# A change to a kernel

A Trainium2 kernel in raw Bass. Each change is traced through the code before it is run; then its result is given, and at the end why.

## The inputs

From the reference program:

~~~python
D_MODEL = 1024
BATCH = 1
SEQ = 512
DEPTH = 2
N_META = 16
POOL_WIDTH = D_MODEL // 2
POOL_WINDOWS = (2, 4, 8, 16)
POOL_GROUPS = len(POOL_WINDOWS)
POOL_GROUP_DIM = POOL_WIDTH // POOL_GROUPS
N_HEADS = 8
QK_NOPE_DIM = 64
QK_ROPE_DIM = 32
QK_HEAD_DIM = QK_NOPE_DIM + QK_ROPE_DIM
V_HEAD_DIM = 64
MLA_WIDTH = N_HEADS * V_HEAD_DIM
KV_LORA_RANK = 256
Q_LORA_RANK = 768
ROPE_THETA = 10000.0
NORM_EPS = 1e-6
Q_BLOCK = 128
MASK_VALUE = -1e30
IN_SPLITS = (POOL_WIDTH, POOL_WIDTH, Q_LORA_RANK, KV_LORA_RANK, QK_ROPE_DIM, MLA_WIDTH, D_MODEL, D_MODEL)
D_IN = sum(IN_SPLITS)
IN_SPLIT_POINTS = tuple(int(v) for v in np.cumsum(IN_SPLITS)[:-1])
DEPTH_2 = 1
N_ATTN_HEADS = 8
SUB_HEAD_DIM = 64
V_HEAD_DIM_2 = 2 * SUB_HEAD_DIM
ATTN_WIDTH = N_ATTN_HEADS * V_HEAD_DIM_2
LAMBDA_BASE = 0.8
LAMBDA_AMP = 0.6
LAMBDA_RATE = 0.3
LRU_WIDTH = 1024
LRU_BLOCKS = 8
LRU_BLOCK_DIM = LRU_WIDTH // LRU_BLOCKS
CONV_WIDTH = 4
CONV_PAD_LEFT = (CONV_WIDTH - 1) // 2
LRU_C = 8.0
def setup_inputs(seed=0):
    out = dict(first_inputs(seed))
    for name, value in second_inputs(seed + 1).items():
        if name != "x":
            out[name + "_2"] = value
    return out
def setup_inputs(seed=0):
    import zlib
    import numpy as np
    out = dict(_drawn_inputs(seed))
    spreads = {}
    factors = {'norm_gain': 3.384,
     'pool_scale': 7.432,
     'q_a_norm_gain': 8.0,
     'kv_a_norm_gain': 8.0,
     'q_norm_gain': 8.0,
     'k_norm_gain': 8.0,
     'b_gates_2': 47.126,
     'q_norm_gain_2': 24.272,
     'k_norm_gain_2': 12.934,
     'attn_subln_gain_2': 109.695,
     'lru_ba_2': 200.0,
     'lru_bi_2': 200.0,
     'norm2_gain_2': 9.779,
     'b_group_router_2': 34.634,
     'b_expert_router_2': 44.8,
     'norm1_gain_2': 3.254,
     'lambda_q1_2': 6.163,
     'lambda_k1_2': 5.797,
     'lambda_k2_2': 5.626,
     'conv_w_2': 27.728,
     'conv_b_2': 64.0,
     'lru_wa_2': 45.512,
     'lru_wi_2': 43.408,
     'lru_lambda_2': 41.824,
     'w_lru_o_2': 8.0}
    for name, (base, spread) in spreads.items():
        noise = np.random.default_rng([zlib.crc32(name.encode()), seed]).standard_normal(out[name].shape)
        drawn = base * np.exp(spread * noise) if base else spread * noise
        out[name] = __import__('jax').numpy.asarray(drawn.astype(out[name].dtype))
    for name, factor in factors.items():
        out[name] = (out[name] * factor).astype(out[name].dtype)
    return out
~~~

## The kernel

This version passes the check below. Parts that the changes do not touch are left out, as marked.

~~~python
import math
from contextlib import ExitStack
import numpy as np
import concourse.bass as bass
from concourse import mybir
from concourse.alu_op_type import AluOpType as ALU
F32 = mybir.dt.float32
I32 = mybir.dt.int32
F32R = mybir.dt.float32r
U32 = mybir.dt.uint32
ACT = mybir.ActivationFunctionType
AX = mybir.AxisListType
P = 128
D = 1024
# ... lines 15 to 20 left out
HEADS = 8
SPAN = 32
NOPE, ROPE, VD = 64, 32, 64
QK = NOPE + ROPE
QR, KVR = 768, 256
QC, KC = QR // P, KVR // P
# ... lines 27 to 32 left out
PAD = 16
LV = 22
C_U, C_Z, C_Q, C_ROPE, C_ZM, C_GP, C_GM = 0, 512, 1024, 2048, 2080, 2592, 3616
# ... lines 36 to 41 stand in the diff
SLOT_F = 4096
LOW = 2 * SLOT_F
# ... lines 44 to 48 left out
K_IOTA = K_LT + P
K_TOKEN = K_IOTA + P
K_FIRST = K_TOKEN + 4
K_ONES = K_FIRST + 16
OVER = 7
K_NTH = K_ONES + 48
K_OE = K_NTH + OVER
K_OT = K_OE + 48
K_END = K_OT + 48
S = SEQ
QT = S // P
# ... lines 60 to 62 left out
G2 = 14
DIRS = 2
# ... lines 65 to 70 stand in the diff
def constants():
    t = np.zeros((P, K_END), np.float32)
# ... lines 73 to 105 left out
class Counts:
# ... lines 107 to 111 left out
        self.layer, self.before = None, {}
    def mark(self, sem, label=None, by=1):
        if self.layer == 0:
            self.before.setdefault(sem.name, self.value.get(sem.name, 0))
        self.value[sem.name] = self.value.get(sem.name, 0) + by
        if label is not None:
            assert (sem.name, label, self.layer) not in self.marks, label
            self.marks[sem.name, label, self.layer] = (self.inside and self.inside[0], self.value[sem.name])
# ... lines 120 to 138 left out
    def at(self, sem, label, back=0):
        if self.known is None:
            return 1
        marks = self.known.marks
        if self.layer is not None and back and self.layer == 0:
            return self.known.before[sem.name]
        if self.layer is not None and (sem.name, label, self.layer) in marks:
            return marks[sem.name, label, self.layer - back][1]
        key = (sem.name, label, None)
        loop, v = marks[key if key in marks else (sem.name, label, LAYERS - 1)]
        return self._value(sem.name, loop, v, back)
# ... lines 150 to 158 left out
def program(nc, a, out, known=None, debug=None):
    n = Counts(known)
    mark, at, now = n.mark, n.at, n.now
    with ExitStack() as ctx:
        def sb(name, shape, dt=F32):
            return ctx.enter_context(nc.sbuf_tensor(name, shape, dt))
# ... lines 165 to 168 left out
        def sem(name):
            return ctx.enter_context(nc.semaphore(name))
# ... lines 171 to 183 left out
        trig, trig_split = sb_split("trig", [P, 2, T])
# ... lines 185 to 195 left out
        router = sb("router", [P, DC, GROUPS + EXPERTS])
        router_bias = sb("router_bias", [P, GROUPS + EXPERTS])
        logits = sb("logits", [P, QT, GROUPS + EXPERTS])
# ... lines 199 to 211 stand in the diff
        probs = [flat[:, i * T:(i + 1) * T] for i in range(3)]
        probsT = [flat[:, 3 * T + i * NT * P:3 * T + (i + 1) * NT * P].rearrange("p (j q) -> p j q", j=NT)
# ... lines 214 to 220 left out
        qkf = qk[:, :, :].rearrange("p c t -> p (c t)")
# ... lines 222 to 273 left out
        padf = upad[:, :, :].rearrange("p c t -> p (c t)")
# ... lines 275 to 279 left out
        rope2_a, rope2_b = v[:, 3, :], v[:, 4, :]
# ... lines 281 to 287 stand in the diff
        R_whole = o_split[:, :, :].rearrange("p c t -> p (c t)")
        vtok = v[:, :, :].rearrange("p c t -> p (c t)")
        flat_split = latent_split[:, :, :].rearrange("p c t -> p (c t)")
# ... lines 291 to 293 left out
        x_up = [flat_split[:, 2 * D:3 * D], vflat[:, 0:D]]
        x_low = [flat_split[:, 3 * D:4 * D], vflat[:, D:2 * D]]
        hid = vtok[:, 2 * D:2 * D + HID]
# ... lines 297 to 303 stand in the diff
        raw = [ring[:, i * SLOT_F:(i + 1) * SLOT_F] for i in (2, 0, 1)] + [hres[:, :, :].rearrange("p c t -> p (c t)")[:, 0:SLOT_F],
                                                                              qkf[:, 0:SLOT_F]]
# ... lines 306 to 313 left out
        R = o[:, :, :].rearrange("p c t -> p (c t)")
        acc = ctx.enter_context(nc.psum_tensor("acc", [P, ACCS, 2, 512], F32))
        psum_filled = sem("psum_filled")
        act_evacuated = sem("act_evacuated")
        dve_evacuated = sem("dve_evacuated")
        act_made = sem("act_made")
        dve_made = sem("dve_made")
# ... lines 321 to 334 left out
        stored = sem("stored")
        squared = sem("squared")
# ... lines 337 to 354 stand in the diff
        def tokens_only(label):
# ... lines 356 to 364 left out
        def rows(w, c0, c1):
# ... lines 366 to 392 left out
        def weight(name, of=ring):
            slot, k, m = shapes1[name]
            at_ = slot * (SLOT_F if name[-1] == "+" else SLOT_F // 2)
# ... lines 396 to 418 left out
        for over in ("+",):
# ... lines 420 to 450 left out
        def unit_tiles(u):
            tiles = [k2[:, i, :] for i in range(DC)] + [padf[:, i * S:(i + 1) * S] for i in range(4)]
# ... lines 453 to 467 left out
        def weight_up(jobs_, i):
            _, name, _ = jobs_[i]
            places = places_up(jobs_)
# ... lines 471 to 516 left out
        def _(sp):
# ... lines 518 to 577 left out
            for n.layer in range(LAYERS):
                for i, (name, src) in enumerate(layer_granules(n.layer)):
                    if n.layer or i >= 4:
                        load_granule(i, name, src)
                    if n.layer == LAYERS - 1 and name == "gm2":
# ... lines 583 to 585 left out
                        for x, gains in enumerate(("q_norm_gain_2", "k_norm_gain_2")):
                            sp.dma_start(gain2[:, x, :], a[gains].to_broadcast([P, SUB])).then_inc(const_loaded, 16)
# ... lines 588 to 596 left out
            for name in GRANULES2:
# ... lines 598 to 604 left out
                if name[:3] == "lru":
                    b0 = 4 * int(name[-1])
                    for kind, x in enumerate(("lru_wa_2", "lru_wi_2")):
                        for d in range(DIRS):
                            at_ = 8 * kind + 4 * d
# ... lines 610 to 615 left out
            def expert_weights(expert, over, kinds=("gate", "up", "down")):
                for x in kinds:
                    name = x + over
                    slot = shapes1[name][0]
                    sp.wait_ge(w_free[slot], at(w_free[slot], ("used", name), back=1))
                    sp.sem_inc(held, 1)
# ... lines 622 to 624 left out
            for i, (kind, e) in enumerate(granules):
# ... lines 626 to 635 left out
                elif slot == SLOTS:
                    sp.wait_ge(psum_filled, at(psum_filled, ("x_tok", QT - 1)))
                    sp.wait_ge(dve_made, at(dve_made, ("h3", DC - 1)))
                    sp.wait_ge(x_in[0], 16)
                else:
                    sp.wait_ge(h_stored, 16 * QT)
# ... lines 642 to 647 stand in the diff
            with sp.If(tiles > 0):
                with sp.Fori(0, tiles) as k:
# ... lines 650 to 658 stand in the diff
                sp.dma_start(debug, hres[:, :, :]).then_inc(stored, 16)
                sp.wait_ge(stored, 16 * QT + 16)
        @block.tensor
        def _(pe):
# ... lines 663 to 675 left out
            def done(ins, label):
                ins.then_inc(psum_filled, 1)
                mark(psum_filled, label)
# ... lines 679 to 765 left out
            for n.layer in range(LAYERS):
# ... lines 767 to 786 left out
                def unit(j):
                    kind, i = units[j]
                    t0, nt = TILES[i]
                    first, count, width = (0, QC, HEADS * QK // 2) if kind == "q" else (QC, KC, D // 2)
# ... lines 791 to 793 left out
                    for k in range(count):
# ... lines 795 to 804 left out
                        up, low = cn_up[first + k][:, t0:t0 + nt], cn_low[first + k][:, t0:t0 + nt]
# ... lines 806 to 868 left out
                def back(x):
# ... lines 870 to 1140 left out
            for j in range(2):
                pe.wait_ge(dve_made, at(dve_made, ("pick", j)))
# ... lines 1143 to 1150 left out
            BANK = {"g": acc[:, 0, 0, :], "eu": acc[:, 0, 1, :], "ht": acc[:, 3, 0, :], "pick": acc[:, 3, 1, :]}
# ... lines 1152 to 1170 left out
            def into_hidden(kind, e):
# ... lines 1172 to 1174 left out
                for half in range(2):
                    pe.wait_ge(w_low_made, 2 * i + half + 1)
                    if (kind, e) == ("gate", 0):
                        pe.wait_ge(dve_evacuated, at(dve_evacuated, ("xt_half" if half == 0 else "xt", 0)))
# ... lines 1179 to 1184 left out
                done(ins, (x, e))
            def turn_hidden(tag):
# ... lines 1187 to 1196 stand in the diff
                        c = half * HID // P // 2 + k
                        for side in range(2):
                            n_ = slice(side * 512, side * 512 + 512)
                            ins = three(TWO["y"][:, side, :], hu[:, c, :], hl[:, c, :], wu[:, k, n_], wl[:, k, n_],
# ... lines 1201 to 1207 stand in the diff
            def freed(name):
# ... lines 1209 to 1235 left out
            def hidden_of(e):
                pe.wait_ge(dve_evacuated, at(dve_evacuated, ("eu", e)))
                if e:
                    pe.wait_ge(act_evacuated, at(act_evacuated, ("ht", e - 1)))
                    pe.wait_ge(dve_evacuated, at(dve_evacuated, ("ht", e - 1)))
                turn_hidden(e)
            def down_of(e):
                pe.wait_ge(act_evacuated, at(act_evacuated, ("ht", e)))
# ... lines 1244 to 1250 stand in the diff
            gate_of(0)
            turn_expert(1)
            into_hidden("up", 0)
            for e in range(EXPERTS - 1):
                gate_of(e + 1)
                hidden_of(e)
# ... lines 1257 to 1264 stand in the diff
            tiles = pe.value_load(over_i[0:1, 0:1], min_val=0, max_val=OVER)
            with pe.If(tiles > 0):
                with pe.Fori(0, tiles) as k:
                    n.enter("over", k, 1)
# ... lines 1269 to 1276 stand in the diff
                    pe.wait_ge(act_evacuated, at(act_evacuated, ("xt", "+")))
                    into_hidden_over("g")
                    into_hidden_over("eu")
                    pe.wait_ge(dve_evacuated, at(dve_evacuated, ("eu", "+")))
                    turn_hidden("+")
                    pe.wait_ge(dve_evacuated, at(dve_evacuated, ("ht", "+")))
                    pe.wait_ge(act_evacuated, at(act_evacuated, ("y", "+"), back=1))
# ... lines 1284 to 1286 left out
        def _(act):
# ... lines 1288 to 1304 left out
            def upper(dst, src, label):
                nc.scalar.activation(dst, src, ACT.Copy).then_inc(act_made, 1)
                mark(act_made, label)
            def weights_upper(jobs_, i):
                if i < len(jobs_):
# ... lines 1310 to 1318 left out
                    elif jobs_ is JOBS_A:
                        if n.layer:
                            act.wait_ge(psum_filled, at(psum_filled, ("ym" if i < 2 else "out", DC - 1), back=1))
# ... lines 1322 to 1342 left out
            def h_upper(c, of):
# ... lines 1344 to 1346 left out
                nc.scalar.activation(h_up[c], hres[:, c, :], ACT.Copy, scale=vecs[:, g:g + 1]).then_inc(act_made, 1)
# ... lines 1348 to 1367 left out
            for n.layer in range(LAYERS):
# ... lines 1369 to 1433 left out
                def unit_turned(j):
# ... lines 1435 to 1440 left out
                    nc.scalar.activation((qT if kind == "q" else kT)[0:QK, :, t0:t0 + nt], src, ACT.Copy,
                                         scale=small[0:QK, g:g + 1]).then_inc(act_evacuated, 1)
# ... lines 1443 to 1460 left out
                def back(x):
# ... lines 1462 to 1569 left out
            def evacuated(ins, label):
                ins.then_inc(act_evacuated, 1)
                mark(act_evacuated, label)
            def made(ins, label):
                ins.then_inc(act_made, 1)
                mark(act_made, label)
# ... lines 1576 to 1743 left out
            def weights_up(j):
                if j >= 2 * len(granules):
                    return
                i, half = divmod(j, 2)
# ... lines 1748 to 1750 left out
                    act.wait_ge(dve_made, at(dve_made, ("lru_y", DC - 1)))
# ... lines 1752 to 1758 stand in the diff
                elif j >= UPS and half:
# ... lines 1760 to 1779 left out
            for i in range(QT):
                evacuated(nc.scalar.activation(h_tok[:, i, :].rearrange("t (k p) -> t p k", k=DC),
                                               both(("h_tok", i)).rearrange("t (p k) -> t p k", k=DC), ACT.Copy,
                                               scale=inv_tok[:, i:i + 1]), ("h_tok", i))
            for i in range(QT):
                evacuated(nc.scalar.activation(x_tok[:, i, :], both(("x_tok", i)), ACT.Copy), ("x_tok", i))
                if i == 1:
# ... lines 1787 to 1792 stand in the diff
            def gated(tag):
# ... lines 1794 to 1808 stand in the diff
                    evacuated(nc.scalar.activation(x_up[e][:, 0:HID], acc[:, 1, 0, :], ACT.Copy), ("xt_half", e))
# ... lines 1810 to 1813 left out
                if e >= 2:
                    act.wait_ge(psum_filled, at(psum_filled, ("eu", e - 2)))
                evacuated(nc.scalar.activation(x_up[e % 2], acc[:, 1, :, :].rearrange("p a b -> p (a b)"), ACT.Copy),
                          ("xt", e))
            def expert_gated(e):
                act.wait_ge(psum_filled, at(psum_filled, ("g", e)))
                if e:
                    act.wait_ge(psum_filled, at(psum_filled, ("ht", e - 1)))
# ... lines 1822 to 1836 stand in the diff
                weights_up(j)
            expert_turned(0)
            expert_turned(1)
# ... lines 1840 to 1851 stand in the diff
                    expert_turned(e + 2)
                weights_up(j + 6)
                weights_up(j + 7)
# ... lines 1855 to 1863 stand in the diff
                with act.Fori(0, tiles) as k:
# ... lines 1865 to 1874 stand in the diff
                dve.wait_ge(psum_filled, at(psum_filled, label))
# ... lines 1876 to 1878 left out
            def chain(ins):
                ins.then_inc(dve_step, 1)
                mark(dve_step)
                dve.wait_ge(dve_step, now(dve_step))
            def made(ins, label):
                ins.then_inc(dve_made, 1)
                mark(dve_made, label)
            def evacuated(ins, label):
                ins.then_inc(dve_evacuated, 1)
                mark(dve_evacuated, label)
            stt, ts = nc.vector.scalar_tensor_tensor, nc.vector.tensor_scalar
# ... lines 1890 to 1956 left out
                evacuated(nc.vector.tensor_copy(sin_tok[:, :, half_:], src[:, 1, :, half_:]), "trig")
# ... lines 1958 to 1968 left out
            for n.layer in range(LAYERS):
# ... lines 1970 to 1992 left out
                def halves(x):
# ... lines 1994 to 2034 left out
                def mixed(g):
# ... lines 2036 to 2038 left out
                    first = const[:, K_CNT + g * PAD:K_CNT + (g + 1) * PAD]
# ... lines 2040 to 2105 left out
                def back(x):
# ... lines 2107 to 2410 left out
            def weights_low(j):
                i, half = divmod(j, 2)
                dve.wait_ge(w_up_made, j + 1)
                nc.vector.tensor_tensor(granule_half(i, half, "low"), granule_half(i, half, "raw"),
                                        granule_half(i, half, "up").bitcast(F32), ALU.subtract).then_inc(w_low_made, 1)
# ... lines 2416 to 2426 left out
            def r(at_, *dims):
                x = R[:, at_:at_ + math.prod(dims)]
                return x if len(dims) == 1 else x.rearrange("p (a b) -> p a b", a=dims[0])
            def spread(x, count):
                return x.unsqueeze(2).to_broadcast([P, x.shape[1], count])
# ... lines 2432 to 2444 left out
            other, own = four.unsqueeze(2).to_broadcast(shape), four.unsqueeze(3).to_broadcast(shape)
# ... lines 2446 to 2465 left out
            by_choice = [P, 2, QT, 16]
# ... lines 2467 to 2472 left out
            def pick(dst, place):
                iota = late(K_IOTA, P).unsqueeze(1).to_broadcast([P, QT, P])
                return tt(dst, iota, place.to_broadcast([P, QT, P]), ALU.is_equal)
            for j in range(2):
                made(pick(picks_whole[j], R[:, R_SLOT + 4 * j:R_SLOT + 4 * j + 4].unsqueeze(2)), ("pick", j))
            evacuated(nc.vector.tensor_copy(R[:, R_P:R_P + 80], src[:, 0:80]), "places")
            evacuated(nc.vector.tensor_copy(rows_of[:, 0:EXPERTS], result2("rows_of")[:, 0:EXPERTS]), "rows_of")
            dve.wait_ge(act_made, at(act_made, "shares"))
            chain(tt(R[:, R_X + 16:R_X + 80], R[:, R_X + 16:R_X + 80], R[:, R_R + 16:R_R + 80], ALU.mult))
            chain(nc.vector.tensor_reduce(R[:, R_S:R_S + 20], r(R_X, 20, 4), AX.X, ALU.add))
            chain(nc.vector.reciprocal(R[:, R_S:R_S + 20], R[:, R_S:R_S + 20]))
# ... lines 2484 to 2489 stand in the diff
                if e == 0:
                    for half, label in enumerate(("xt_half", "xt")):
# ... lines 2492 to 2497 left out
                if e >= 2:
                    dve.wait_ge(psum_filled, at(psum_filled, ("eu", e - 2)))
                evacuated(tt(x_low[e % 2], acc[:, 1, :, :].rearrange("p a b -> p (a b)"), x_up[e % 2].bitcast(F32),
                             ALU.subtract), ("xt", e))
            def expert_hidden(e):
                dve.wait_ge(psum_filled, at(psum_filled, ("eu", e)))
                dve.wait_ge(act_evacuated, at(act_evacuated, ("g", e)))
# ... lines 2505 to 2513 stand in the diff
            for e in range(EXPERTS - 1):
# ... lines 2515 to 2520 left out
                expert_hidden(e + 1)
# ... lines 2522 to 2533 stand in the diff
            flags = R[:, R_A:R_A + 48]
            chain(nc.vector.tensor_tensor_scan(R[:, R_A + 48:R_A + 96], late(K_ONES, 48), flags, 0.0,
# ... lines 2536 to 2542 left out
            chain(nc.vector.tensor_reduce(over_t[:, :], lst2, AX.X, ALU.add))
            chain(tt(lst, lst, late(K_OE, 48).unsqueeze(1).to_broadcast(shape), ALU.mult))
# ... lines 2545 to 2575 stand in the diff
                evacuated(tt(hid_by_chunk, hid_by_chunk, acc[:, 0, 1, :].rearrange("s (p k) -> s k p", k=HID // P), ALU.mult), ("eu", tag))
            def hidden_turned(tag):
                dve.wait_ge(psum_filled, at(psum_filled, ("ht", tag)))
                evacuated(nc.vector.tensor_copy(hid_t, acc[:, 3, 0, :].rearrange("p (k s) -> p k s", s=P)),
                          ("ht", tag))
# ... lines 2581 to 2608 stand in the diff
            mark(pool_step)
# ... lines 2610 to 2613 left out
            def chain(ins):
                ins.then_inc(pool_step, 1)
                mark(pool_step)
                pool.wait_ge(pool_step, now(pool_step))
# ... lines 2618 to 2633 left out
            def low_part(dst, src, up, of, label):
                pool.wait_ge(act_made, at(act_made, of))
                nc.gpsimd.tensor_tensor(dst, src, up.bitcast(F32), ALU.subtract).then_inc(pool_made, 1)
# ... lines 2637 to 2641 left out
            for n.layer in range(LAYERS):
                pool.wait_ge(square_sum, at(square_sum, "sum", back=1))
                for c in range(1, QC + KC):
                    first = 0 if c < QC else QC
# ... lines 2646 to 2648 left out
                    if c == first + 1:
                        pool.wait_ge(act_evacuated, at(act_evacuated, ("c", first)))
# ... lines 2651 to 2694 left out
            def weights2_lower(i):
                label, name, j = JOBS_2[i]
                pool.wait_ge(act_made, at(act_made, ("wup",) + label))
                nc.gpsimd.tensor_tensor(columns2(name, j, ring_split), columns2(name, j), weight2_up(i).bitcast(F32),
                                        ALU.subtract).then_inc(pool_made, 1)
# ... lines 2700 to 2719 left out
            for c in range(DC):
                pool.wait_ge(act_evacuated, at(act_evacuated, ("lg", c)))
                nc.gpsimd.tensor_tensor(gelu[c], gelu[c], inv2, ALU.mult).then_inc(pool_made, 1)
# ... lines 2723 to 2731 stand in the diff
                pool.wait_ge(act_made, at(act_made, ("sq2", c)))
# ... lines 2733 to 2738 left out
            pool.wait_ge(dve_evacuated, at(dve_evacuated, "rows_of"))
            for e in range(EXPERTS):
                if e >= 2:
# ... lines 2742 to 2747 stand in the diff
                with pool.Fori(0, tiles) as k:
                    n.enter("over", k, 1)
                    pool.wait_ge(dve_made, at(dve_made, ("rows_of", "+")))
                    pool.sem_inc(held, 1)
# ... lines 2752 to 2765 stand in the diff
       "norm1_gain_2", "w_in_2", "b_gates_2", "q_norm_gain_2", "k_norm_gain_2", "lambda_q1_2", "lambda_k1_2",
# ... lines 2767 to 2787 left out
~~~

## The check

Each version is built for the chip and then run in the instruction-level simulator with its race detector on. The run must end, and the outputs must be finite and agree with the reference within bounds. A version can fail by a data race, a semaphore race, a deadlock, NaN or inf, wrong values, a read of memory that it has not written, or a refusal by the build. The simulator fills memory that was never written with NaN and refuses most reads of bytes that still belong to an earlier tile.

## Change 1, to the kernel above

~~~diff
--- before.py
+++ after.py
@@ -36,6 +36,7 @@
 R_L, R_A, R_B, R_R, R_S, R_X, R_M, R_W, R_P, R_Q, R_WT, R_END = (
     0, 80, 400, 720, 800, 824, 904, 968, 1032, 1112, 1176, 1184)
 R_V = 1200
+R_BY, R_WS, R_TW, R_WP = 1880, 2008, 2024, 2032
 R_KEY, R_TOP, R_SLOT = R_A, R_A + 128, R_A + 132
 R_SEL, R_TO = (R_B, R_B + 64), (R_B + 128, R_B + 192)
 SLOTS = 3
@@ -65,6 +66,8 @@
 TAPS = 4
 GROUPS, EPG = 4, 4
 EXPERTS = GROUPS * EPG
+ADDED = 2
+FETCHED = EXPERTS - ADDED
 HID = 512
 V_N1, V_N2, V_BG, V_SUB, V_CW, V_CB, V_BA, V_BI, V_LM, V_END = (
     0, 8, 16, 32, 33, 65, 73, 89, 105, 121)
@@ -199,13 +202,14 @@
         rt = sb("rt", [P, 1, 8])
         rows_of = sb("rows_of", [P, EXPERTS + 1], U32)
         back_rows = sb("back_rows", [P, 8], U32)
+        added_rows = sb("added_rows", [P, ADDED], U32)
         over_i = sb("over_i", [P, 1 + OVER], I32)
         over_t = sb("over_t", [P, OVER])
         inv = sb("inv", [P, T])
         def late(k, count):
             return rope_w[:, k - K_TIE:k - K_TIE + count]
         h_rows = nc.dram_tensor("h_rows", (S, D), F32, kind="Internal").ap()
-        y_rows = nc.dram_tensor("y_rows", ((EXPERTS + OVER) * P, D), F32, kind="Internal").ap()
+        y_rows = nc.dram_tensor("y_rows", ((FETCHED + 1) * P, D), F32, kind="Internal").ap()
         qT, kT = qk[:, 0:HEADS, :], qk[:, HEADS:, :]
         cq, ckv = latent[:, 0:QC, :], latent[:, QC:, :]
         flat = latent[:, :, :].rearrange("p c t -> p (c t)")
@@ -281,7 +285,6 @@
         PAIRS = 16
         x_tok = workf[:, 0:QT * D].rearrange("p (i d) -> p i d", i=QT)
         h_tok = qkf[:, 0:QT * D].rearrange("p (i d) -> p i d", i=QT)
-        returned = qkf[:, 0:8 * D].rearrange("p (i d) -> p i d", i=8)
         zpf = zp[:, :, :].rearrange("p c t -> p (c t)")
         picks, picks_whole = ([x[:, :, :].rearrange("p c t -> p (c t)")[:, i * 512:(i + 1) * 512]
                                .rearrange("p (i s) -> p i s", i=QT) for i in range(2)] for x in (trig, trig_split))
@@ -297,7 +300,9 @@
         hid_by_chunk, hid_by_run = hid.rearrange("s (k p) -> s k p", p=P), hid.rearrange("s (k p) -> s p k", p=P)
         by_run = lambda x: x.rearrange("s (p k) -> s p k", k=HID // P)
         ht_up, ht_low = kropef_split[:, 0:HID], kropef_split[:, HID:2 * HID]
+        last_up, last_low = flat_split[:, 3 * D:3 * D + HID], flat_split[:, 3 * D + HID:4 * D]
         y_out = gate[:, :, :].rearrange("p c t -> p (c t)")[:, 0:D]
+        y_last = flat[:, 2 * D:3 * D]
         x_exp = flat[:, 2 * D:3 * D].rearrange("p (k s) -> p k s", k=DC)
         hid_t = kropef[:, 0:HID].rearrange("p (k s) -> p k s", k=HID // P)
         RAW, UPS, HALF_W = 5, 6, SLOT_F // 2
@@ -337,18 +342,15 @@
         square_sum = sem("square_sum")
         sum_step = sem("sum_step")
         y_zeroed = sem("y_zeroed")
-        summed = sem("summed")
         raw_loaded = [sem(f"raw_loaded{i}") for i in range(RAW)]
         w_up_made = sem("w_up_made")
         w_low_made = sem("w_low_made")
         first_half = sem("first_half")
         x_in = [sem(f"x_in{i}") for i in range(2)]
-        combined = sem("combined")
         h_stored = sem("h_stored")
         x_gathered = sem("x_gathered")
-        y_stored = sem("y_stored")
         y_main = sem("y_main")
-        all_stored = sem("all_stored")
+        y_added = sem("y_added")
         rows_back = [sem(f"rows_back{i}") for i in range(QT)]
         held = sem("held")
         TOKENS = {"z", "pg", "gp", "yp", "zm", "gm", "ym", "out"}
@@ -642,6 +644,9 @@
                     sp.wait_ge(x_in[0], 16)
                 sp.dma_start(raw[slot], a[f"w_expert_{kind}_2"][0, e].rearrange("(p k) n -> p (k n)", p=P))\
                     .then_inc(raw_loaded[slot], 16)
+            for i in range(QT):
+                sp.wait_ge(rows_back[i], 32)
+                sp.dma_start(out[0, i * P:(i + 1) * P, :], x_tok[:, i, :]).then_inc(stored, 16)
             sp.wait_ge(psum_filled, at(psum_filled, ("y", EXPERTS - 1)))
             sp.wait_ge(dve_made, at(dve_made, "over"))
             tiles = sp.value_load(over_i[0:1, 0:1], min_val=0, max_val=OVER)
@@ -650,9 +655,6 @@
                     n.enter("over", k, 1)
                     expert_weights(sp.value_load(over_i[0:1, bass.ds(k + 1, 1)], min_val=0, max_val=EXPERTS - 1), "+")
                     n.leave()
-            for i in range(QT):
-                sp.wait_ge(combined, i + 1)
-                sp.dma_start(out[0, i * P:(i + 1) * P, :], x_tok[:, i, :]).then_inc(stored, 16)
             sp.wait_ge(stored, 16 * QT)
             if debug is not None:
                 sp.wait_ge(dve_evacuated, at(dve_evacuated, ("out2", DC - 1)))
@@ -1187,10 +1189,11 @@
                 for k in range(HID // P):
                     ins = nc.tensor.transpose(BANK["ht"][:, k * P:(k + 1) * P], hid[:, k * P:(k + 1) * P], ident)
                 done(ins, ("ht", tag))
-            def out_of_hidden(e):
+            def out_of_hidden(e, halves=range(2)):
                 i = granule_no["down", e]
-                hu, hl = (t.rearrange("p (k s) -> p k s", k=HID // P) for t in (ht_up, ht_low))
-                for half in range(2):
+                hu, hl = (t.rearrange("p (k s) -> p k s", k=HID // P)
+                          for t in ((ht_up, ht_low) if e < EXPERTS - 1 else (last_up, last_low)))
+                for half in halves:
                     pe.wait_ge(w_low_made, 2 * i + half + 1)
                     wu, wl = granule_half(i, half, "up"), granule_half(i, half, "low")
                     for k in range(HID // P // 2):
@@ -1201,7 +1204,8 @@
                                         c == 0, c == HID // P - 1)
                     if half == 0:
                         ins.then_inc(first_half, 1)
-                done(ins, ("y", e))
+                if half == 1:
+                    done(ins, ("y", e))
             def weights_of(name):
                 slot = shapes1[name][0]
                 pe.wait_ge(w_loaded[slot], at(w_loaded[slot], name))
@@ -1244,7 +1248,22 @@
                 pe.wait_ge(dve_evacuated, at(dve_evacuated, ("ht", e)))
                 if e:
                     pe.wait_ge(act_evacuated, at(act_evacuated, ("y", e - 1)))
-                out_of_hidden(e)
+                out_of_hidden(e, range(1) if e == EXPERTS - 2 else range(2))
+            def slot_weights():
+                pe.wait_ge(dve_made, at(dve_made, "by_choice"))
+                for j in range(2):
+                    for i in range(QT):
+                        at_ = R_BY + 64 * j + 16 * i
+                        ins = nc.tensor.matmul(BANK["pick"][:, 0:EXPERTS], picks[j][:, i, :], R[:, at_:at_ + EXPERTS],
+                                               start=(j == 0 and i == 0), stop=(j == 1 and i == QT - 1))
+                done(ins, "slot_weights")
+            def rows_added():
+                for x in range(ADDED):
+                    pe.wait_ge(dve_made, at(dve_made, ("added_pick", x)))
+                    for i in range(QT):
+                        ins = nc.tensor.matmul(BANK["pick"][:, 32 + x:33 + x], picks[x][:, i, :], late(K_TOKEN + i, 1),
+                                               start=(i == 0), stop=(i == QT - 1))
+                done(ins, "added_rows")
             keep_busy(BANK["pick"], 4, const[:, 0:512])
             turn_expert(0)
             keep_busy(BANK["pick"], 2, const[:, 0:512])
@@ -1257,8 +1276,13 @@
                 into_hidden("up", e + 1)
                 if e + 2 < EXPERTS:
                     turn_expert(e + 2)
+                if e == 0:
+                    slot_weights()
+                if e == 4:
+                    rows_added()
                 down_of(e)
             hidden_of(EXPERTS - 1)
+            out_of_hidden(EXPERTS - 2, range(1, 2))
             down_of(EXPERTS - 1)
             pe.wait_ge(dve_made, at(dve_made, "over"))
             pe.wait_ge(act_evacuated, at(act_evacuated, ("y", EXPERTS - 1)))
@@ -1269,8 +1293,8 @@
                     pe.wait_ge(dve_made, at(dve_made, ("pick", "+")))
                     pe.sem_inc(held, 1)
                     for i in range(QT):
-                        ins = nc.tensor.matmul(BANK["pick"][:, 0:1], picks[0][:, i, :],
-                                               late(K_TOKEN + i, 1), start=(i == 0), stop=(i == QT - 1))
+                        ins = nc.tensor.matmul(BANK["pick"][:, 0:2], picks[0][:, i, :],
+                                               R[:, R_TW + 2 * i:R_TW + 2 * i + 2], start=(i == 0), stop=(i == QT - 1))
                     done(ins, ("pick", "+"))
                     pe.wait_ge(x_gathered, at(x_gathered, ("x", "+")))
                     turn_tokens(("xt", "+"), x_gath[0])
@@ -1752,7 +1776,7 @@
                 elif j == 2:
                     act.wait_ge(psum_filled, at(psum_filled, ("yl", DC - 1)))
                 elif j == 3:
-                    act.wait_ge(y_zeroed, 16 * OVER)
+                    act.wait_ge(y_zeroed, 16)
                 elif j < UPS:
                     act.wait_ge(psum_filled, at(psum_filled, "logits"))
                     act.wait_ge(psum_filled, at(psum_filled, ("h_tok", QT - 1)))
@@ -1787,6 +1811,7 @@
                     act.wait_ge(dve_made, at(dve_made, "shifted"))
                     made(nc.scalar.activation(R[:, R_X:R_X + 80], R[:, R_X:R_X + 80], ACT.Exp), "shares")
             def turned(label):
+                act.wait_ge(y_added, at(y_added, ("y", "+"), back=1))
                 act.wait_ge(psum_filled, at(psum_filled, label))
                 evacuated(nc.scalar.activation(x_exp, acc[:, 1, :, :].rearrange("p a (k s) -> p (a k) s", s=P),
                                                ACT.Copy), label)
@@ -1794,15 +1819,11 @@
                 act.wait_ge(psum_filled, at(psum_filled, ("g", tag)))
                 act.wait_ge(dve_evacuated, at(dve_evacuated, ("ht", tag), back=1))
                 evacuated(nc.scalar.activation(hid_by_run, by_run(acc[:, 0, 0, :]), ACT.Silu), ("g", tag))
-            def results(over, row):
+            def results(over):
                 act.wait_ge(psum_filled, at(psum_filled, ("y", over)))
-                act.wait_ge(y_stored, at(y_stored, ("y", over), back=1))
-                evacuated(nc.scalar.activation(y_out, acc[:, 2, :, :].rearrange("p a b -> p (a b)"), ACT.Copy),
-                          ("y", over))
-                act.wait_ge(act_evacuated, at(act_evacuated, ("y", over)))
-                act.sem_inc(held, 1)
-                act.dma_start(y_rows[bass.ds(row, P), :], y_out).then_inc(y_stored, 16)
-                mark(y_stored, ("y", over), 16)
+                act.wait_ge(dve_made, at(dve_made, ("rows_of", over)))
+                evacuated(nc.scalar.activation(y_out, acc[:, 2, :, :].rearrange("p a b -> p (a b)"), ACT.Copy,
+                                               scale=R[:, R_WP:R_WP + 1]), ("y", over))
             def expert_turned(e):
                 if e == 0:
                     act.wait_ge(psum_filled, at(psum_filled, ("xt_half", e)))
@@ -1822,15 +1843,22 @@
                 evacuated(nc.scalar.activation(hid_by_run, by_run(acc[:, 0, 0, :]), ACT.Silu), ("g", e))
             def hidden_up(e):
                 act.wait_ge(psum_filled, at(psum_filled, ("ht", e)))
-                if e:
+                if e == EXPERTS - 1:
+                    act.wait_ge(psum_filled, at(psum_filled, ("eu", e - 1)))
+                elif e:
                     act.wait_ge(psum_filled, at(psum_filled, ("y", e - 1)))
-                evacuated(nc.scalar.activation(ht_up, acc[:, 3, 0, :], ACT.Copy), ("ht", e))
+                evacuated(nc.scalar.activation(ht_up if e < EXPERTS - 1 else last_up, acc[:, 3, 0, :], ACT.Copy), ("ht", e))
             def expert_out(e):
                 act.wait_ge(psum_filled, at(psum_filled, ("y", e)))
-                if e:
+                if e == 0:
+                    act.wait_ge(dve_made, at(dve_made, "slot_weights"))
+                elif e <= FETCHED:
                     act.wait_ge(y_main, 16 * e)
-                evacuated(nc.scalar.activation(y_out, acc[:, 2, :, :].rearrange("p a b -> p (a b)"), ACT.Copy),
-                          ("y", e))
+                evacuated(nc.scalar.activation(y_out if e < EXPERTS - 1 else y_last,
+                                               acc[:, 2, :, :].rearrange("p a b -> p (a b)"), ACT.Copy,
+                                               scale=R[:, R_WS + e:R_WS + e + 1]), ("y", e))
+                if e >= FETCHED:
+                    return
                 act.wait_ge(act_evacuated, at(act_evacuated, ("y", e)))
                 act.dma_start(y_rows[e * P:(e + 1) * P, :], y_out).then_inc(y_main, 16)
             for j in range(EARLY_SPLITS, UPS):
@@ -1840,12 +1868,14 @@
             expert_gated(0)
             for e in range(EXPERTS - 1):
                 j = 2 * granule_no["gate", e + 1]
+                if e == FETCHED:
+                    expert_out(e - 1)
                 weights_up(j + 2)
                 weights_up(j + 3)
                 weights_up(j + 4)
                 expert_gated(e + 1)
                 hidden_up(e)
-                if e:
+                if e and e < FETCHED:
                     expert_out(e - 1)
                 weights_up(j + 5)
                 if e + 2 < EXPERTS:
@@ -1855,9 +1885,6 @@
             hidden_up(EXPERTS - 1)
             expert_out(EXPERTS - 2)
             expert_out(EXPERTS - 1)
-            act.sem_inc(y_stored, 1)
-            mark(y_stored)
-            act.wait_ge(y_main, 16 * EXPERTS)
             act.wait_ge(dve_made, at(dve_made, "over"))
             tiles = act.value_load(over_i[0:1, 0:1], min_val=0, max_val=OVER)
             with act.If(tiles > 0):
@@ -1865,10 +1892,8 @@
                     n.enter("over", k, 1)
                     turned(("xt", "+"))
                     gated("+")
-                    results("+", k * P + EXPERTS * P)
+                    results("+")
                     n.leave()
-            act.wait_ge(y_stored, tiles * 16 + 1)
-            act.sem_inc(all_stored, 1)
         @block.vector
         def _(dve):
             def result(label):
@@ -2484,6 +2509,8 @@
             chain(tt(r(R_S + 4, 4, 4), r(R_S + 4, 4, 4), spread(R[:, R_S:R_S + 4], 4), ALU.mult))
             chain(tt(r(R_W, 16, 4), r(R_X + 16, 16, 4), spread(R[:, R_S + 4:R_S + 20], 4), ALU.mult))
             chain(tt(R[:, R_W:R_W + 64], R[:, R_W:R_W + 64], R[:, R_M:R_M + 64], ALU.mult))
+            made(tt(r(R_BY, 2, 64), r(R_SEL[0], 2, 64), R[:, R_W:R_W + 64].unsqueeze(1).to_broadcast([P, 2, 64]), ALU.mult),
+                 "by_choice")
             for j in range(EARLY_SPLITS, UPS):
                 weights_low(j)
             def expert_low(e):
@@ -2505,9 +2532,41 @@
                 evacuated(tt(hid_by_chunk, hid_by_chunk, acc[:, 0, 1, :].rearrange("s (p k) -> s k p", k=HID // P), ALU.mult), ("eu", e))
             def hidden_low(e):
                 dve.wait_ge(act_evacuated, at(act_evacuated, ("ht", e)))
-                if e:
+                if e and e < EXPERTS - 1:
                     dve.wait_ge(psum_filled, at(psum_filled, ("y", e - 1)))
-                evacuated(tt(ht_low, acc[:, 3, 0, :], ht_up.bitcast(F32), ALU.subtract), ("ht", e))
+                up, low = (ht_up, ht_low) if e < EXPERTS - 1 else (last_up, last_low)
+                evacuated(tt(low, acc[:, 3, 0, :], up.bitcast(F32), ALU.subtract), ("ht", e))
+            places = r(R_Q, QT, 16)
+            tokens_of = late(K_TOKEN, QT).unsqueeze(2).to_broadcast([P, QT, 16])
+            def slot_weights():
+                dve.wait_ge(psum_filled, at(psum_filled, "slot_weights"))
+                made(nc.vector.tensor_copy(R[:, R_WS:R_WS + EXPERTS], acc[:, 3, 1, 0:EXPERTS]), "slot_weights")
+            def places_of_all():
+                counts = R[:, R_P + 64:R_P + 80].unsqueeze(1).to_broadcast([P, QT, 16])
+                chain(stt(out=places, in0=r(R_P, QT, 16), scalar=-2.0, in1=tokens_of, op0=ALU.mult, op1=ALU.add))
+                chain(tt(places, places, counts, ALU.add))
+                chain(ts(R[:, R_V:R_V + 64], R[:, R_M:R_M + 64], -1.0, 1.0, ALU.mult, ALU.add))
+                chain(tt(R[:, R_Q:R_Q + 64], R[:, R_Q:R_Q + 64], R[:, R_V:R_V + 64], ALU.mult))
+                chain(tt(R[:, R_Q:R_Q + 64], R[:, R_Q:R_Q + 64], R[:, R_P:R_P + 64], ALU.add))
+            def added_pick(x):
+                e = FETCHED + x
+                made(pick(picks[x], places[:, :, e:e + 1]), ("added_pick", x))
+            def added_rows_kept():
+                dve.wait_ge(psum_filled, at(psum_filled, "added_rows"))
+                made(nc.vector.tensor_copy(added_rows[:, :], acc[:, 3, 1, 32:32 + ADDED]), "added_rows")
+            def rows_fetched():
+                base, ok, row = (R[:, x:x + 8] for x in (R_S, R_S + 8, R_WT))
+                own, slot = late(K_TOKEN, 1), R[:, R_SLOT:R_SLOT + 8]
+                first = late(K_FIRST, 16).unsqueeze(1).to_broadcast([P, 8, 16])
+                chain(tt(r(R_KEY, 8, 16), r(R_SEL[0], 8, 16), first, ALU.mult))
+                chain(nc.vector.tensor_reduce(base, r(R_KEY, 8, 16), AX.X, ALU.add))
+                chain(ts(ok, slot, float(P), None, ALU.is_lt))
+                chain(stt(out=ok, in0=base, scalar=float(FETCHED * P), in1=ok, op0=ALU.is_lt, op1=ALU.mult))
+                chain(stt(out=row, in0=base, scalar=-float(FETCHED * P + 1), in1=slot, op0=ALU.add, op1=ALU.add))
+                chain(ts(row, row, own, None, ALU.subtract))
+                chain(tt(row, row, ok, ALU.mult))
+                chain(ts(row, row, own, float(FETCHED * P), ALU.add, ALU.add))
+                made(nc.vector.tensor_copy(back_rows[:, :], row), "back_rows")
             expert_low(0)
             expert_low(1)
             expert_hidden(0)
@@ -2522,12 +2581,19 @@
                 if e + 2 < EXPERTS:
                     expert_low(e + 2)
                 weights_low(j + 6)
+                if e == EXPERTS - 2:
+                    hidden_low(EXPERTS - 1)
                 weights_low(j + 7)
-            hidden_low(EXPERTS - 1)
-            chain(stt(out=R[:, R_Q:R_Q + 64], in0=R[:, R_P:R_P + 64], scalar=1.0, in1=R[:, R_M:R_M + 64],
-                      op0=ALU.add, op1=ALU.mult))
-            chain(ts(R[:, R_Q:R_Q + 64], R[:, R_Q:R_Q + 64], -1.0, None, ALU.add))
-            places = r(R_Q, QT, 16)
+                if e == 0:
+                    slot_weights()
+                elif e == 1:
+                    places_of_all()
+                elif e - 2 < ADDED:
+                    added_pick(e - 2)
+                elif e == 4:
+                    added_rows_kept()
+                elif e == 5:
+                    rows_fetched()
             counts = R[:, R_P + 64:R_P + 80].unsqueeze(1).to_broadcast([P, 3, 16])
             edges = late(K_OT, 48).rearrange("p (t e) -> p t e", t=3)
             chain(tt(r(R_A, 3, 16), counts, edges, ALU.is_gt))
@@ -2545,31 +2611,6 @@
             chain(nc.vector.tensor_reduce(R[:, R_B + 1:R_B + 1 + OVER], lst, AX.X, ALU.add))
             chain(nc.vector.tensor_copy(R[:, R_B:R_B + 1], R[:, R_A + 95:R_A + 96]))
             made(nc.vector.tensor_copy(over_i[:, :], R[:, R_B:R_B + 1 + OVER]), "over")
-            first = late(K_FIRST, 16).unsqueeze(1).to_broadcast([P, QT, 16])
-            chain(tt(r(R_V, QT, 16), r(R_P, QT, 16), first, ALU.add))
-            base = R[:, R_A + 48:R_A + 96]
-            step = R[:, R_A + 96:R_A + 144]
-            chain(ts(base, base, float(P), float((EXPERTS - 1) * P + 1), ALU.mult, ALU.add))
-            chain(tt(base, base, late(K_OT, 48), ALU.subtract))
-            chain(tt(step[:, 16:48], base[:, 16:48], base[:, 0:32], ALU.subtract))
-            chain(tt(step[:, 0:16], base[:, 0:16], late(K_FIRST, 16), ALU.subtract))
-            for t in range(3):
-                beyond = r(R_A + 144, QT, 16)
-                chain(ts(beyond, r(R_P, QT, 16), float(P * (t + 1)), None, ALU.is_ge))
-                chain(tt(beyond, beyond, step[:, 16 * t:16 * t + 16].unsqueeze(1).to_broadcast([P, QT, 16]),
-                         ALU.mult))
-                chain(tt(r(R_V, QT, 16), r(R_V, QT, 16), beyond, ALU.add))
-            chain(tt(R[:, R_V:R_V + 64], R[:, R_V:R_V + 64], R[:, R_M:R_M + 64], ALU.mult))
-            chain(nc.vector.tensor_reduce(R[:, R_S:R_S + 4], r(R_V, QT, 16), AX.X, ALU.max))
-            chain(nc.vector.tensor_reduce(R[:, R_S + 4:R_S + 8], r(R_V, QT, 16), AX.X, ALU.add))
-            chain(tt(r(R_A, QT, 16), r(R_V, QT, 16), spread(R[:, R_S:R_S + 4], 16), ALU.is_equal))
-            chain(tt(R[:, R_A:R_A + 64], R[:, R_A:R_A + 64], R[:, R_W:R_W + 64], ALU.mult))
-            chain(nc.vector.tensor_reduce(R[:, R_WT:R_WT + 4], r(R_A, QT, 16), AX.X, ALU.add))
-            chain(tt(R[:, R_A:R_A + 64], R[:, R_W:R_W + 64], R[:, R_A:R_A + 64], ALU.subtract))
-            chain(nc.vector.tensor_reduce(R[:, R_WT + 4:R_WT + 8], r(R_A, QT, 16), AX.X, ALU.add))
-            chain(tt(R[:, R_S + 4:R_S + 8], R[:, R_S + 4:R_S + 8], R[:, R_S:R_S + 4], ALU.subtract))
-            chain(ts(R[:, R_S:R_S + 8], R[:, R_S:R_S + 8], -1.0, None, ALU.add))
-            made(nc.vector.tensor_copy(back_rows[:, :], R[:, R_S:R_S + 8]), "back_rows")
             def hidden(tag):
                 dve.wait_ge(psum_filled, at(psum_filled, ("eu", tag)))
                 dve.wait_ge(act_evacuated, at(act_evacuated, ("g", tag)))
@@ -2581,28 +2622,23 @@
             dve.wait_ge(dve_made, at(dve_made, "over"))
             tiles = dve.value_load(over_i[0:1, 0:1], min_val=0, max_val=OVER)
             with dve.If(tiles > 0):
+                which = R[:, R_TW:R_TW + 2 * QT].rearrange("p (i x) -> p i x", x=2)
+                chain(nc.vector.tensor_copy(which[:, :, 0:1], late(K_TOKEN, QT).unsqueeze(2)))
                 with dve.Fori(0, tiles) as k:
                     n.enter("over", k, 1)
                     expert = dve.value_load(over_i[0:1, bass.ds(k + 1, 1)], min_val=0, max_val=EXPERTS - 1)
                     mine = R[:, R_A:R_A + 4]
+                    chain(nc.vector.tensor_copy(which[:, :, 1:2], r(R_W, QT, 16)[:, :, bass.ds(expert, 1)]))
                     chain(nc.vector.tensor_copy(mine.unsqueeze(2), places[:, :, bass.ds(expert, 1)]))
                     chain(ts(mine, mine, over_t[:, bass.ds(k, 1)], None, ALU.subtract))
                     made(pick(picks[0], mine.unsqueeze(2)), ("pick", "+"))
                     dve.wait_ge(psum_filled, at(psum_filled, ("pick", "+")))
+                    dve.wait_ge(y_added, at(y_added, ("y", "+"), back=1))
+                    chain(nc.vector.tensor_copy(R[:, R_WP:R_WP + 1], acc[:, 3, 1, 1:2]))
                     made(nc.vector.tensor_copy(rows_of[:, 0:1], acc[:, 3, 1, 0:1]), ("rows_of", "+"))
                     hidden("+")
                     hidden_turned("+")
                     n.leave()
-            for i in range(QT):
-                dve.wait_ge(rows_back[i], 32)
-                for j in range(2):
-                    ins = stt(out=x_tok[:, i, :], in0=returned[:, 2 * i + j, :],
-                              scalar=R[:, R_WT + 4 * j + i:R_WT + 4 * j + i + 1], in1=x_tok[:, i, :],
-                              op0=ALU.mult, op1=ALU.add)
-                    if j == 0:
-                        ins.then_inc(summed, 1)
-                        dve.wait_ge(summed, i + 1)
-                ins.then_inc(combined, 1)
         @block.gpsimd
         def _(pool):
             nc.gpsimd.memset(vrows2, 0.0).then_inc(pool_step, 1)
@@ -2723,9 +2759,7 @@
                 mark(pool_made, ("lgs", c))
             pool.wait_ge(dve_made, at(dve_made, ("lru_y", DC - 1)))
             chain(nc.gpsimd.memset(padf[:, 0:D], 0.0))
-            for k in range(OVER):
-                pool.dma_start(y_rows[(EXPERTS + k) * P:(EXPERTS + k + 1) * P, :], padf[:, 0:D])\
-                    .then_inc(y_zeroed, 16)
+            pool.dma_start(y_rows[FETCHED * P:(FETCHED + 1) * P, :], padf[:, 0:D]).then_inc(y_zeroed, 16)
             for c in range(1, DC - 1):
                 if c == 1:
                     pool.wait_ge(act_made, at(act_made, ("sq2", 0)))
@@ -2742,6 +2776,27 @@
                     pool.wait_ge(psum_filled, at(psum_filled, ("xt", e - 2)))
                 nc.gpsimd.indirect_dma_start(x_gath[e % 2], None, h_rows,
                                              bass.IndirectOffsetOnAxis(rows_of[:, e:e + 1], 0)).then_inc(x_in[e % 2], 16)
+            pool.wait_ge(dve_made, at(dve_made, "back_rows"))
+            pool.wait_ge(act_evacuated, at(act_evacuated, ("x_tok", QT - 1)))
+            pool.wait_ge(y_zeroed, 16)
+            pool.wait_ge(y_main, 16 * FETCHED)
+            for j in range(2):
+                for i in range(QT):
+                    if j:
+                        pool.wait_ge(rows_back[i], 16)
+                    nc.gpsimd.indirect_dma_start(x_tok[:, i, :], None, y_rows,
+                                                 bass.IndirectOffsetOnAxis(back_rows[:, 4 * j + i:4 * j + i + 1], 0),
+                                                 compute_op=ALU.add).then_inc(rows_back[i], 16)
+            def add_rows(rows, source):
+                nc.gpsimd.indirect_dma_start(out[0], bass.IndirectOffsetOnAxis(rows, 0), source, None,
+                                             compute_op=ALU.add).then_inc(y_added, 16)
+            pool.wait_ge(stored, 16 * QT)
+            pool.wait_ge(dve_made, at(dve_made, "added_rows"))
+            for x in range(ADDED):
+                pool.wait_ge(act_evacuated, at(act_evacuated, ("y", FETCHED + x)))
+                add_rows(added_rows[:, x:x + 1], y_out if x < ADDED - 1 else y_last)
+                mark(y_added, None, 16)
+                pool.wait_ge(y_added, 16 * (x + 1))
             pool.wait_ge(dve_made, at(dve_made, "over"))
             tiles = pool.value_load(over_i[0:1, 0:1], min_val=0, max_val=OVER)
             with pool.If(tiles > 0):
@@ -2752,14 +2807,12 @@
                     nc.gpsimd.indirect_dma_start(x_gath[0], None, h_rows,
                                                  bass.IndirectOffsetOnAxis(rows_of[:, 0:1], 0)).then_inc(x_gathered, 16)
                     mark(x_gathered, ("x", "+"), 16)
+                    pool.wait_ge(act_evacuated, at(act_evacuated, ("y", "+")))
+                    pool.sem_inc(held, 1)
+                    add_rows(rows_of[:, 0:1], y_out)
+                    mark(y_added, ("y", "+"), 16)
+                    pool.wait_ge(y_added, at(y_added, ("y", "+")))
                     n.leave()
-            pool.wait_ge(dve_made, at(dve_made, "back_rows"))
-            pool.wait_ge(all_stored, 1)
-            for i in range(QT):
-                for j in range(2):
-                    nc.gpsimd.indirect_dma_start(returned[:, 2 * i + j, :], None, y_rows,
-                                                 bass.IndirectOffsetOnAxis(back_rows[:, 4 * j + i:4 * j + i + 1], 0))\
-                        .then_inc(rows_back[i], 16)
     return n
 _IN = ("x", "positions", "meta_tokens", "norm_gain", "w_in", "pool_w_group", "pool_scale", "pool_w_up",
        "q_a_norm_gain", "kv_a_norm_gain", "w_q_b", "w_kv_b", "q_norm_gain", "k_norm_gain", "mla_w_up", "w_out",
~~~

### Trace

1. Hunks in order.
- Constants: R_BY 1880, R_WS 2008, R_TW 2024, R_WP 2032; ADDED 2, FETCHED 14.
- Buffers: `added_rows` is new; `y_rows` shrinks to 15*128 rows; `returned` is gone; `last_up`/`last_low` at flat 3D:4D; `y_last` at flat 2D:3D.
- Semaphores: `summed`, `combined`, `y_stored`, `all_stored` removed; `y_added` new.
- SP: output stores move before the over tiles and wait on `rows_back[i]` 32.
- PE: down 14 is split around `hidden_of(15)`; `slot_weights` (e=0) and `rows_added` (e=4) use bank (3,1); the over pick gains a weight column.
- ACT: the outputs are scaled, expert 13's output moves earlier, 14 and 15 have no DMA to `y_rows`.
- DVE: by_choice, slot weights, all-token places, added picks, fetched rows; the final sum is removed.
- Pool: one zero block, accumulating gathers into `x_tok`, accumulating scatters into `out`.

2. R layout. R_BY holds 128 columns to 2008, R_WS 16 to 2024, R_TW 8 to 2032, R_WP one. No printed use of R reaches 1880; the list at R_V is left out. The declaration of `o` is left out too, so its width cannot be formed.

3. Slot weights. by_choice is R_SEL (2x64, contiguous at R_B) times R_W, laid out 64j+16i+e, which is what PE reads with `at_`. Picks are one-hot by slot, so out[slot, e] is the weight, and 0 for an empty slot. Does the bank (3,1) write meet an earlier DVE read? PE waits for "by_choice", which DVE issues after the evacuations "places" and "rows_of". Closed. DVE copies after psum "slot_weights"; ACT's `expert_out(0)` waits on that copy.

4. Picks reuse. `added_pick(0)` at DVE e=2 rewrites picks[0]; its last reader is PE `slot_weights`, awaited by DVE at e=0. `rows_added` waits for each pick, which follows the DVE read of columns 0:16. Its second start=True clears bits of a finished group, not data, as the Trainium skill's PSUM page states. The over pick comes after DVE awaited "added_rows". Closed.

5. Do accumulating scatters see repeated rows? places = (token + count - 2P)(1-M) + P. For a member it is P; for a non-member, count + token - P, that is, count plus the non-members before it. This is a permutation of 0..511. Each 128-slot tile therefore names 128 distinct tokens, and non-members carry R_W = 0. The uniqueness rule for indices on the DMA page is met. Over tiles cover places up to 511 in the same way.

6. Fetched rows. The old code subtracted 1 at the end, so K_FIRST is 128e+1. For e=13: 1665 < 1792, ok. For e=14: 1793, not ok. The row is 128e+slot when ok, else 1792+own partition, at most 1919 in a 1920-row tensor. R_KEY covers R_A..R_A+128 and R_SLOT starts at R_A+132, so slots survive. R_B is overwritten only after the loop.

7. `x_tok` accumulation. Pool waits for back_rows, x_tok evacuation, y_zeroed 16, y_main 224 (14 DMAs). For each i, the j=1 gather waits rows_back[i] 16, so the two read-modify-writes do not overlap. SP stores after 32. Pool scatters only after stored 64. The ordering asked for by the DMA page is present at every one.

8. ACT trips. e=1: `expert_out(0)` scales, then DMA, y_main 16. e=13: `expert_out(12)`. e=14: `expert_out(13)` at the top, waiting for y 13; PE reaches it in trip 13 after turn 15 and down 13, whose weight halves end at ACT trip 13's j+7 at the latest. After the loop: 14 waits y_main 224, 15 writes y_last. Does y 15 overwrite a live source? y_last is x_up[0], last read by eu 14, which precedes y 15 on PE. Closed.

9. Could the split down 14 deadlock? PE at e=14: down 14 half 0 needs act y 13 (early), dve ht 14, low half j+4. Then `hidden_of(15)` needs eu 15. ACT finishes its weights, then `hidden_up(15)` waits ht 15 and eu 14, not y 14. DVE does weights_low(j+6), hidden_low(15), weights_low(j+7). PE half 1 of down 14 needs j+5, already made by the printed ordering; down 15 half 1 needs j+7, which follows hidden_low(15). The up slot for j+7 frees with gate 15, consumed at the start of trip 14. No cycle. first_half increments keep granule order.

10. Hidden buffers. Down 14 half 1 still reads ht_up/ht_low while 15 uses last_up/last_low, in x_low[0], last read by eu 14; ACT waits for that and DVE follows ACT's ht 15. The y 14 accumulation stays open in banks 2 while the transposes write (3,0), another bank. Closed.

11. Over loop, k=0. y_added stands at 32 from the two marks; back=1 of a mark worth 48 gives 32. ACT's `turned` writes x_exp, the same bytes as y_last, after that wait. DVE's rows_of and R_WP writes wait likewise; `results` waits for rows_of "+", so y_out is free. k=1: wait 48, after the first scatter finished, which frees y_out, rows_of and R_WP. R_TW is rewritten after psum pick of trip 0. PE writes bank (3,1) only after DVE's new pick, behind its old reads.

12. Circular waits at the end? Pool's scatters need stored 64, SP needs rows_back, Pool issues these earlier with y_main; SP's stores come after weight loads that need neither rows_back nor stored. ACT and DVE wait on y_added only inside the over loop. Removed y_stored and all_stored waits guarded y_out's reuse and the y_rows reads; the over rows no longer exist there, and the y_added and y_main waits cover the rest.

13. Operand legality: accumulate is on the GpSimd queue as the DMA page requires; scale operands are [P,1] fp32 in SBUF; GpSimd touches no PSUM; the indices are u32. No build refusal shows in the printed lines.

14. Weighing: no fault follows. The riskiest new access is the accumulate into `out` over rows already stored, closed by `pool.wait_ge(stored, 16 * QT)` and by each `pool.wait_ge(y_added, ...)` between scatters; next is x_exp over y_last, closed by ACT's y_added wait. Residual doubt sits in R's width and the unprinted helper lines. The forecast is a pass.

Verdict before the run: it passes the check (chance of passing: 77 in 100).

### Result

The version read memory that it had not written, or went out of bounds.

~~~text
RuntimeError: Attempt to read data for sbuf tensor trig (id: 32) accessed memory that's potentially conflicting with
  - trig_split (line 169, 
~~~

## Trying a fix

The message says that a read made through `trig` met bytes that belong to `trig_split`; it is cut after "line 169", so the reader is recounted from the code. `picks` are views of `trig`, `picks_whole` views of `trig_split`, over the same bytes. DVE writes the one-hot picks through `picks_whole[j]` under ("pick", j). The change's PE `slot_weights` reads them as `picks[j][:, i, :]`, before `added_pick` writes anything through `picks`. Step 4 ordered these accesses in time but did not check which tensor owns the bytes. The repair must read through the writer's tensor while keeping the fp32 operand, as other lines do with `.bitcast(F32)`. Changing the writer would likely disturb left-out readers of `picks_whole`. `rows_added` and the over pick read `picks` after a write through `picks`, so they stay.

~~~diff
--- before.py
+++ after.py
@@ -1255,5 +1255,5 @@
                     for i in range(QT):
                         at_ = R_BY + 64 * j + 16 * i
-                        ins = nc.tensor.matmul(BANK["pick"][:, 0:EXPERTS], picks[j][:, i, :], R[:, at_:at_ + EXPERTS],
+                        ins = nc.tensor.matmul(BANK["pick"][:, 0:EXPERTS], picks_whole[j][:, i, :].bitcast(F32), R[:, at_:at_ + EXPERTS],
                                                start=(j == 0 and i == 0), stop=(j == 1 and i == QT - 1))
                 done(ins, "slot_weights")
~~~

The stationary operand now names `trig_split`, which wrote the bytes, and keeps the fp32 dtype beside `R`. Ones and zeros are the same values under either view, and no count or wait changes. DVE's "by_choice" precedes this matmul, so its reads of `R_SEL` through `R` likely passed already. The remaining risk is a later fault that this one hid, in the accumulating gathers and scatters or the over loop, none of which had been reached. Chance of passing: 77 in 100.

The patched version passed the check.

The pass confirms that the read's tensor name was the whole fault, and no second fault shows; the version was not run on a chip. The patch quiets the check: same bytes, fp32 type and waits, nothing given up. One reading is off. The cause says "Step 4 ordered these accesses in time", but step 4 ordered only the later rewrite after this read, and step 3 only the reads of bank (3,1). What puts the first pick writes before this read is PE's earlier wait for ("pick", j); its wait for "by_choice", which DVE issues after them, covers them too. The body of `sb_split` is left out; that the two names share bytes is taken from the message, and the type of `trig_split` from the `.bitcast(F32)` on like views. No other printed place needs mending.

## Why change 1 failed

Most reads, this matmul's among them, must go through the tensor whose write the checker last recorded on those bytes; the rule is inferred from the message, which is cut short, and from the pass of the patched version. Before the change, no printed line read the first two picks through `trig`: the only printed matmul on `picks` was the over tile's, after its own write under that name. The 0/1 picks have the same value in either type, so a chip would likely read them right either way. That is not run; only the checker objects.

The trace in hindsight. Step 3 went wrong. It says "Picks are one-hot by slot, so out[slot, e] is the weight" and tests only order, closing on the "by_choice" wait and on bank (3,1). It took the two names as interchangeable and never asked which one the bytes had been written under, though both printed lines were at hand.

Step 4 repeated the gap: it says that `added_pick(0)` "rewrites picks[0]", although the first write went to `picks_whole[0]`. Its ordering argument holds, and the write under `picks` is what makes `rows_added` legal. Step 13 checked engines and dtypes, not names. Step 14 is then false where it says "no fault follows"; its residual doubt named R's width and the helper lines, not the second name.

Step 9 cites "printed ordering" for the j+5 half of the weights, while part of that loop is not printed; the patched version shows no deadlock in the simulator.

To carry over. When a change adds a reader of a buffer that has two tensor names over the same bytes, find the last write before that read and check that it used the same name, apart from checking the waits.
